# A change to a kernel

A Trainium2 kernel in Tile for eight cores. Each change is traced through the code before it is run; then its result is given, and at the end why.

## The inputs

From the reference program:

~~~python
D_MODEL = 1024
BATCH = 1
SEQ = 256
DEPTH = 1
CONV_DIM = D_MODEL
CONV_WIDTH = 3
N_HEADS = 16
HEAD_DIM = 64
ATTN_DIM = N_HEADS * HEAD_DIM
MOBA_BLOCK = 256
TOP_BLOCKS = 3
Q_CHUNK = 32
ROPE_THETA = 10000.0
IN_PROJ_DIM = 3 * CONV_DIM + 3 * ATTN_DIM + 2 * D_MODEL
N_EXPERTS = 32
TOP_K = 4
D_FF = D_MODEL
SWIGLU_LIMIT = 7.0
SWIGLU_ALPHA = 1.702
MOE_BLOCK = 128
EPS = 1e-5
kernel_name = "hybrid_gated_conv_moba_moe_block"
_drawn_inputs = setup_float32
def setup_float32(seed: int = 0) -> dict:
    key = jax.random.key(0)
    ks = jax.random.split(key, 16)
    f32 = jnp.float32
    nrm = lambda k, shape, fan_in: jax.random.normal(k, shape, f32) * (fan_in ** -0.5)
    return {
        "x": jax.random.normal(ks[0], (BATCH, SEQ, D_MODEL), f32),
        "norm_mix_g": 1.0 + 0.02 * jax.random.normal(ks[1], (D_MODEL,), f32),
        "w_in": nrm(ks[2], (D_MODEL, IN_PROJ_DIM), D_MODEL),
        "conv_w": nrm(ks[3], (CONV_WIDTH, CONV_DIM), CONV_WIDTH),
        "w_conv_out": nrm(ks[4], (CONV_DIM, D_MODEL), CONV_DIM),
        "w_attn_out": nrm(ks[5], (ATTN_DIM, D_MODEL), ATTN_DIM),
        "w_out": nrm(ks[6], (D_MODEL, D_MODEL), D_MODEL),
        "norm_ffn_g": 1.0 + 0.02 * jax.random.normal(ks[7], (D_MODEL,), f32),
        "router_w": nrm(ks[8], (D_MODEL, N_EXPERTS), D_MODEL),
        "router_b": 0.01 * jax.random.normal(ks[9], (N_EXPERTS,), f32),
        "w_gate_up": nrm(ks[10], (N_EXPERTS, D_MODEL, 2 * D_FF), D_MODEL),
        "b_gate_up": 0.02 * jax.random.normal(ks[11], (N_EXPERTS, 2 * D_FF), f32),
        "w_down": nrm(ks[12], (N_EXPERTS, D_FF, D_MODEL), D_FF),
        "b_down": 0.02 * jax.random.normal(ks[13], (N_EXPERTS, D_MODEL), f32),
        "norm_final_g": 1.0 + 0.02 * jax.random.normal(ks[14], (D_MODEL,), f32),
    }
def setup_float32(seed=0):
    import zlib
    import numpy as np
    out = dict(_drawn_inputs(seed))
    spreads = {}
    factors = {'b_gate_up': 5.658, 'b_down': 6.434, 'norm_final_g': 2.879}
    for name, (base, spread) in spreads.items():
        noise = np.random.default_rng([zlib.crc32(name.encode()), seed]).standard_normal(out[name].shape)
        drawn = base * np.exp(spread * noise) if base else spread * noise
        out[name] = __import__('jax').numpy.asarray(drawn.astype(out[name].dtype))
    for name, factor in factors.items():
        out[name] = (out[name] * factor).astype(out[name].dtype)
    return out
def setup_inputs():
    return {k: jnp.asarray(v).astype(jnp.bfloat16) for k, v in setup_float32(0).items()}
~~~

## The kernel

This version passes the check below. Lines that stand in the diff are not repeated here, as marked.

~~~python
import numpy as np
import ml_dtypes
import concourse.bass as bass
from concourse import mybir
BF = mybir.dt.bfloat16
F16 = mybir.dt.float16
F32 = mybir.dt.float32
AF = mybir.ActivationFunctionType
ALU = mybir.AluOpType
AX = mybir.AxisListType
GROUPS = [list(range(8))]
EPS = 1e-5
CAP = 64
RING = 56
DEPTH = 4
NGU = 64
NPIECE = 96
def input_shard_spec():
    sh = ("core_a", "core_b", "hbm")
    return {
        "w_in": (None, sh),
        "conv_w": (None, sh),
        "w_conv_out": (None, sh),
        "w_attn_out": (None, sh),
        "w_out": (sh, None),
        "w_gate_up": (sh, None, None),
        "b_gate_up": (sh, None),
        "w_down": (sh, None, None),
        "b_down": (sh, None),
    }
def _constants():
    p = np.arange(128)
    ident = np.eye(128)
    mask = np.where(p[None, :] <= p[:, None], 0.0, -1e30)
    cbf = np.concatenate([ident, mask, ident / 8], axis=1).astype(ml_dtypes.bfloat16)
    inv = (np.float32(10000.0) ** (-(np.arange(32, dtype=np.float32)) / np.float32(32))).astype(np.float32)
    ang = np.arange(256, dtype=np.float32)[None, :] * inv[p % 32][:, None]
    rot = np.zeros((128, 128))
    for m in range(128):
        if m % 64 < 32:
            rot[m + 32, m] = -1.0
        else:
            rot[m - 32, m] = 1.0
    crope = np.concatenate([rot, np.cos(ang), np.sin(ang)], axis=1).astype(np.float16)
    lower = (p[:, None] < p[None, :]).astype(np.float32)
    z = np.zeros((128, 240))
    z[p, 112 + p % 16] = 1.0
    iota = np.broadcast_to(np.arange(CAP), (128, CAP))
    m16 = (p[:, None] % 16 == p[None, :] % 16).astype(np.float32)
    c16 = np.concatenate([ident, lower, m16, z, iota], axis=1).astype(np.float16)
    blk = np.zeros((16, 1024 + 4 * CAP + 128))
    for c in range(16):
        blk[c, c * 64 : (c + 1) * 64] = 1.0
    for e in range(4):
        blk[e, 1024 + e * CAP : 1024 + (e + 1) * CAP] = 2.0
    for j in range(8):
        blk[j, 1280 + j * 16 : 1280 + (j + 1) * 16] = 1.0
    return cbf, crope, c16, blk.astype(np.float16)
def kernel(tc, ins, outs):
    nc = tc.nc
    out = outs[0]
    cbf_np, crope_np, c16_np, blk_np = _constants()
    cbf_d = nc.inline_tensor(cbf_np, "cbf_d")
    crope_d = nc.inline_tensor(crope_np, "crope_d")
    c16_d = nc.inline_tensor(c16_np, "c16_d")
    blk_d = nc.inline_tensor(blk_np, "blk_d")
    pid_v = nc.vector.partition_id()
    with (
        tc.sbuf_pool(name="wring", bufs=RING) as wpool,
        tc.sbuf_pool(name="keep", bufs=1) as keep,
    ):
        wdma = []
        def weight_piece(n):
            if n < NGU:
                e, k, half = n // 16, (n // 2) % 8, n % 2
                t = wpool.tile([128, 1024], BF, tag="w", name=f"wgu{n}")
                src = ins["w_gate_up"][e].rearrange("(p k) f -> p k f", k=8)[:, k, half * 1024 : (half + 1) * 1024]
            else:
                m = n - NGU
                cb, e, half = m // 8, (m // 2) % 4, m % 2
                t = wpool.tile([128, 4, 256], BF, tag="w", name=f"wd{n}")
                src = ins["w_down"][e].rearrange("(c p) f -> p c f", p=128)[
                    :, half * 4 : half * 4 + 4, cb * 256 : (cb + 1) * 256
                ]
            d = nc.sync.dma_start(out=t[:], in_=src)
            if len(wdma) >= DEPTH:
                tc.add_manual_dep(
                    d.ins,
                    wdma[-DEPTH].ins.name,
                    mybir.DependencyInfo(mybir.DependencyClass.Sync, mybir.DependencyReason.DATA),
                    reason="bounded queue",
                )
            wdma.append(d)
            return t
        pieces = {}
# ... lines 96 to 108 stand in the diff
        c16 = keep.tile([128, 128 * 3 + 240 + CAP], F16, name="c16")
        m32 = keep.tile([128, 128], F32, name="m32")
        blk = keep.tile([16, 1024 + 4 * CAP + 128], F16, name="blk")
        bgu = keep.tile([16, 4, 128], BF, name="bgu")
        bdn = keep.tile([4, 1024], BF, name="bdn")
        grow = keep.tile([8, 2, 128], BF, name="grow")
        gfb = keep.tile([128, 2, 128], F32, name="gfb")
        ones16 = keep.tile([128, 128], F16, name="ones16")
        ident16, lower16, m16c = c16[:, 0:128], c16[:, 128:256], c16[:, 256:384]
        zsel = c16[:, 384:624]
        iota16 = c16[:, 624 : 624 + CAP]
        nc.vector.memset(ones16[:], 1.0)
        epst = keep.tile([128, 1], F32, name="epst")
        dummy = keep.tile([128, 1], F32, name="dummy")
        nc.vector.memset(epst[:], EPS)
        nc.scalar.activation(out=dummy[:], in_=epst[:], func=AF.Sqrt)
        def rsqrt_mean(dst, src):
            nc.scalar.activation(out=dst, in_=src, func=AF.Sqrt, scale=1.0 / 1024, bias=epst[:])
            nc.vector.reciprocal(dst, dst)
        def preload(func, after):
            nc.scalar.activation(out=dummy[:], in_=after, func=func, scale=0.0, bias=epst[:])
# ... lines 130 to 135 stand in the diff
            X = [A.tile([128, 1024], BF, name=f"X{t}") for t in range(2)]
            for t in range(2):
# ... lines 138 to 154 stand in the diff
                nc.sync.dma_start(out=w[:], in_=ins[nm].rearrange("(p r) c -> p r c", r=8))
                WO[nm] = w
# ... lines 157 to 213 stand in the diff
                    zp[c // 2][:, c % 2, :],
                    lhsT=win[k][:, c * 128 : (c + 1) * 128],
                    rhs=xT[k][:],
                    start=(k == 0 and c % 2 == 0),
                    stop=(k == 7 and c % 2 == 1),
                )
            for k in range(6):
                for c in range(8):
                    zmm(k, c)
            for c in range(8):
                for k in (6, 7):
                    zmm(k, c)
                if c % 2 == 1:
                    i = c // 2
                    if i % 2 == 0:
# ... lines 229 to 236 stand in the diff
            U = A.tile([128, 258], F32, name="U")
            nc.vector.memset(U[:, 0:2], 0.0)
            qz = A.tile([128, 2, 256], F16, name="qz")
# ... lines 240 to 260 stand in the diff
            nc.vector.tensor_tensor(out=r2[:], in0=Zr[:], in1=sinb, op=ALU.mult)
            kT = A.tile([128, 256], F16, name="kT")
            for h in range(2):
                sl = slice(64 * h, 64 * h + 64)
# ... lines 265 to 274 stand in the diff
            )
# ... lines 276 to 360 stand in the diff
                    dps[t, f] = psum(f"d{t}{f}", [128, 512])
                    nc.tensor.matmul(
                        dps[t, f][:], lhsT=ident8, rhs=X[t][:, f * 512 : (f + 1) * 512], start=True, stop=False
                    )
            for t in range(2):
                for f in range(2):
                    fs = slice(f * 512, (f + 1) * 512)
                    nc.tensor.matmul(
                        dps[t, f][:], lhsT=m16[:, t * 128 : (t + 1) * 128], rhs=wout[:, fs], start=False, stop=True
                    )
                    if f == 0:
                        nc.vector.tensor_copy(PD[:, t, fs], dps[t, f][:])
# ... lines 373 to 379 stand in the diff
                    F[:],
                    lhsT=zsel[:, 112 - 16 * j : 240 - 16 * j],
                    rhs=RX[:, :, j * 128 : (j + 1) * 128],
                    start=(j == 0),
                    stop=(j == 7),
                )
            sf = A.tile([128, 2], F32, name="sf")
            jf = A.tile([128, 2, 128], F32, tag="y0", name="jf")
            nc.scalar.activation(out=jf[:, 0, :], in_=F[:, 0, :], func=AF.Square, accum_out=sf[:, 0:1])
            nc.scalar.activation(out=jf[:, 1, :], in_=F[:, 1, :], func=AF.Square, accum_out=sf[:, 1:2])
            nc.vector.tensor_copy(h32[:], F[:])
            sfp = psum("sfp", [128, 2])
            nc.tensor.matmul(sfp[:], lhsT=m32[:], rhs=sf[:], start=True, stop=True)
# ... lines 393 to 421 stand in the diff
            ex = A.tile([16, 2, 32], F32, name="ex")
            sw = A.tile([16, 2], F32, name="sw")
            W = A.tile([16, 2, 32], F32, name="W")
            for t in range(2):
                nc.vector.max(out=m8[:, t, :], in_=L[:, t, :])
            nc.vector.tensor_scalar_mul(nm[:], m8[:, :, 0], -1.0)
            for t in range(2):
                nc.scalar.activation(out=ex[:, t, :], in_=L[:, t, :], func=AF.Exp, bias=nm[:, t : t + 1])
                nc.vector.tensor_scalar(
                    out=mk[:, t, :], in0=L[:, t, :], scalar1=m8[:, t, 3:4], scalar2=None, op0=ALU.is_ge
                )
            for t in range(2):
                nc.vector.scalar_tensor_tensor(
                    out=ex[:, t, :],
                    in0=ex[:, t, :],
                    scalar=1.0,
                    in1=mk[:, t, :],
                    op0=ALU.mult,
                    op1=ALU.mult,
                    accum_out=sw[:, t : t + 1],
                )
# ... lines 443 to 455 stand in the diff
            wloc = WA[:, :, bass.ds(pid_v * 4, 4)]
            nc.vector.tensor_scalar(out=ml[:], in0=wloc, scalar1=0.0, scalar2=None, op0=ALU.is_gt)
            nc.vector.tensor_scalar_mul(wl[:], wloc, 0.5)
            pos = psum("pos", [128, 2, 4])
            nc.tensor.matmul(pos[:, 0, :], lhsT=lower16, rhs=ml[:, 0, :], start=True, stop=True)
            nc.tensor.matmul(pos[:, 1, :], lhsT=lower16, rhs=ml[:, 1, :], start=True, stop=False)
            nc.tensor.matmul(pos[:, 1, :], lhsT=ones16[:], rhs=ml[:, 0, :], start=False, stop=True)
            pm = A.tile([128, 2, 4], F32, name="pm")
            nc.vector.tensor_scalar(
                out=pm[:], in0=ml[:], scalar1=-4096.0, scalar2=4096.0, op0=ALU.mult, op1=ALU.add
            )
            nc.vector.tensor_add(pm[:], pm[:], pos[:])
            OH = [A.tile([128, 4, CAP], F16, name=f"OH{t}") for t in range(2)]
            OHW = A.tile([128, 2, 4, CAP], F16, tag="y1", name="OHW")
            for t in range(2):
                nc.vector.tensor_tensor(
                    out=OH[t][:],
                    in0=pm[:, t, :].unsqueeze(2).to_broadcast([128, 4, CAP]),
                    in1=iota16.unsqueeze(1).to_broadcast([128, 4, CAP]),
                    op=ALU.is_equal,
                )
            for t in range(2):
                nc.gpsimd.tensor_tensor(
                    out=OHW[:, t, :, :],
                    in0=OH[t][:],
                    in1=wl[:, t, :].unsqueeze(2).to_broadcast([128, 4, CAP]),
                    op=ALU.mult,
                )
            for k in range(8):
                xs = psum(f"xs{k}", [128, 4 * CAP])
                for t in range(2):
                    nc.tensor.matmul(
                        xs[:],
                        lhsT=HA[t][:, k::8],
                        rhs=OH[t][:].rearrange("p e s -> p (e s)"),
                        start=(t == 0),
                        stop=(t == 1),
                    )
                if k % 2 == 0:
                    nc.vector.tensor_copy(xsT[:, k, :], xs[:])
                else:
                    nc.scalar.copy(xsT[:, k, :], xs[:])
            for e in range(4):
                st = psum(f"st{e}", [CAP, 256], F16)
                for t in range(2):
                    nc.tensor.transpose(st[:, t * 128 : (t + 1) * 128], OHW[:, t, e, :], ident16)
                nc.scalar.copy(SelW[:, e, :], st[:])
        with (
            tc.sbuf_pool(name="ph2", bufs=2, reuse_waits="tile") as B,
            tc.psum_pool(name="ps2", bufs=1) as PS,
        ):
            aTs = []
            for e in range(4):
                G = PS.tile([128, 8, CAP], F32, tag="g", bufs=2, name=f"G{e}")
                Up = PS.tile([128, 8, CAP], F32, tag="u", bufs=2, name=f"U{e}")
                for half, dst in enumerate((G, Up)):
                    nc.tensor.matmul(
                        dst[:].rearrange("p c s -> p (c s)"),
                        lhsT=bgu[:, e, :],
                        rhs=blk[:, half * 512 : (half + 1) * 512],
                        start=True,
                        stop=False,
                    )
                for k in range(8):
                    for half, dst in enumerate((G, Up)):
                        w = pieces[e * 16 + 2 * k + half]
                        for c in range(8):
                            nc.tensor.matmul(
                                dst[:, c, :],
                                lhsT=w[:, c * 128 : (c + 1) * 128],
                                rhs=xsT[:, k, e * CAP : (e + 1) * CAP],
                                start=False,
                                stop=(k == 7 and c == 7),
                            )
                issue(RING + 16 * e, RING + 16 * (e + 1))
                g = B.tile([128, 8, CAP], F32, tag="g", name=f"g{e}")
                th = B.tile([128, 8, CAP], F32, tag="th", name=f"th{e}")
                u = B.tile([128, 8, CAP], F32, tag="u", name=f"u{e}")
                aT = B.tile([128, 8, CAP], F16, tag="aT", bufs=4, name=f"aT{e}")
                nc.vector.tensor_scalar_min(g[:], G[:], 7.0)
                nc.scalar.activation(out=th[:], in_=g[:], func=AF.Tanh, scale=0.851)
                nc.vector.tensor_scalar(out=u[:], in0=Up[:], scalar1=7.0, scalar2=-7.0, op0=ALU.min, op1=ALU.max)
                nc.vector.scalar_tensor_tensor(
                    out=g[:], in0=th[:], scalar=1.0, in1=g[:], op0=ALU.add, op1=ALU.mult
                )
                nc.vector.scalar_tensor_tensor(
                    out=aT[:], in0=u[:], scalar=1.0, in1=g[:], op0=ALU.add, op1=ALU.mult
                )
                aTs.append(aT)
            preload(AF.Sqrt, aTs[3][:, 0, 0:1])
            h16 = B.tile([128, 2, 128], F16, name="h16", bufs=1)
# ... lines 547 to 555 stand in the diff
                        lhsT=blk[0:4, 1024 + e * CAP : 1024 + (e + 1) * CAP],
                        rhs=bdn[:, cb * 256 : (cb + 1) * 256],
                        start=True,
                        stop=False,
                    )
                    for c in range(8):
                        w = pieces[NGU + cb * 8 + e * 2 + c // 4]
                        nc.tensor.matmul(
                            Yp[:], lhsT=aTs[e][:, c, :], rhs=w[:, c % 4, :], start=False, stop=(c == 7)
                        )
                    y16 = B.tile([CAP, 256], F16, tag="y16", name=f"y{cb}{e}")
                    if e % 2 == 0:
# ... lines 568 to 611 stand in the diff
~~~

## The check

Each version is built for the chip and then run in the instruction-level simulator with its race detector on. The run must end, and the outputs must be finite and agree with the reference within bounds. A version can fail by a data race, a semaphore race, a deadlock, NaN or inf, wrong values, a read of memory that it has not written, or a refusal by the build. The simulator fills memory that was never written with NaN and refuses most reads of bytes that still belong to an earlier tile. Tile gives a tile its slot at its first write; tiles of one tag take their slots in the order in which the code first writes them, while other ready work may be reordered; a deadlock over slots is found when the kernel is built.

## Change 1, to the kernel above

~~~diff
--- before.py
+++ after.py
@@ -96,13 +96,16 @@
         def issue(n0, n1):
             for n in range(n0, min(n1, NPIECE)):
                 pieces[n] = weight_piece(n)
-        def exchange(*specs):
-            with tc.collective(replica_groups=GROUPS, shared_outs=[s[0] for s in specs], sems=1) as cc:
-                inc = 0
-                for dst, src, kw in specs:
-                    inc += cc.remote_dma_broadcast_einops(dst, src, remote_sem=cc.sems[0], **kw)
-                cc.wait_inc(cc.sems[0], inc, acquire=[s[0] for s in specs])
+        def send(cc, sem, *specs):
+            inc = 0
+            for dst, src, kw in specs:
+                inc += cc.remote_dma_broadcast_einops(dst, src, remote_sem=cc.sems[sem], **kw)
+            cc.wait_inc(cc.sems[sem], inc, acquire=[s[0] for s in specs])
         HA = [keep.tile([128, 1024], F16, name=f"HA{t}") for t in range(2)]
+        ZR = keep.tile([128, 8, 256], F16, name="ZR")
+        PAA = keep.tile([128, 8, 2, 256], F16, name="PAA")
+        RX = keep.tile([128, 2, 1024], F16, name="RX")
+        WA = keep.tile([128, 2, 32], F32, name="WA")
         h32 = keep.tile([128, 2, 128], F32, name="h32")
         xsT = keep.tile([128, 8, 4 * CAP], F16, name="xsT")
         SelW = keep.tile([CAP, 4, 256], F16, name="SelW")
@@ -130,6 +133,11 @@
         with (
             tc.sbuf_pool(name="ph1", bufs=1) as A,
             tc.psum_pool(name="ps1", bufs=8) as PS,
+            tc.collective(
+                replica_groups=GROUPS,
+                shared_outs=[t[:] for t in (ZR, PAA, RX, HA[0], HA[1], WA)],
+                sems=5,
+            ) as cc,
         ):
             def psum(name, shape, dt=F32):
                 return PS.tile(shape, dt, tag="ps", name=name)
@@ -138,17 +146,17 @@
                 nc.sync.dma_start(out=X[t][:], in_=ins["x"][0, t * 128 : (t + 1) * 128, :])
             cbf = A.tile([128, 384], BF, name="cbf")
             ident_bf, mask_bf, ident8 = cbf[:, 0:128], cbf[:, 128:256], cbf[:, 256:384]
-            nc.scalar.dma_start(out=cbf[:], in_=cbf_d[:, :])
             gmix_b = A.tile([128, 8], BF, name="gmix_b")
-            nc.scalar.dma_start(out=gmix_b[:], in_=ins["norm_mix_g"].rearrange("(p k) -> p k", k=8))
+            nc.sync.dma_start(out=c16[:], in_=c16_d[:, :])
+            nc.sync.dma_start(out=gmix_b[:], in_=ins["norm_mix_g"].rearrange("(p k) -> p k", k=8))
             wins = [A.tile([128, 2, 1024], BF, tag=f"w{i}", name=f"win{i}") for i in range(4)]
             win = [wins[k // 2][:, k % 2, :] for k in range(8)]
             for k in range(8):
                 nc.sync.dma_start(out=win[k], in_=ins["w_in"].rearrange("(p k) f -> p k f", k=8)[:, k, :])
+            nc.sync.dma_start(out=cbf[:], in_=cbf_d[:, :])
             crope = A.tile([128, 640], F16, name="crope")
-            nc.scalar.dma_start(out=crope[:], in_=crope_d[:, :])
+            nc.sync.dma_start(out=crope[:], in_=crope_d[:, :])
             rot16, cos16, sin16 = crope[:, 0:128], crope[:, 128:384], crope[:, 384:640]
-            nc.scalar.dma_start(out=c16[:], in_=c16_d[:, :])
             WO = {}
             for nm in ("w_conv_out", "w_attn_out"):
                 w = A.tile([128, 8, 128], BF, name=nm + "_t")
@@ -157,57 +165,51 @@
             wout = A.tile([128, 1024], BF, name="wout")
             nc.sync.dma_start(out=wout[:], in_=ins["w_out"][:, :])
             cw_b = A.tile([128, 3], BF, name="cw_b")
+            rw_b = A.tile([128, 8, 32], BF, name="rw_b")
+            rb_b = A.tile([1, 32], BF, name="rb_b")
+            nc.gpsimd.dma_start(out=blk[:], in_=blk_d[:, :])
+            for i, nm in enumerate(("norm_ffn_g", "norm_final_g")):
+                nc.gpsimd.dma_start(out=grow[:, i, :], in_=ins[nm].rearrange("(j c) -> j c", j=8))
             nc.gpsimd.dma_start(out=cw_b[:], in_=ins["conv_w"].rearrange("t c -> c t"))
-            rw_b = A.tile([128, 8, 32], BF, name="rw_b")
             nc.gpsimd.dma_start(out=rw_b[:], in_=ins["router_w"].rearrange("(j c) e -> c j e", c=128))
-            rb_b = A.tile([1, 32], BF, name="rb_b")
             nc.gpsimd.dma_start(out=rb_b[:], in_=ins["router_b"].rearrange("(o e) -> o e", o=1))
-            nc.gpsimd.dma_start(out=blk[:], in_=blk_d[:, :])
             nc.gpsimd.dma_start(out=bgu[:], in_=ins["b_gate_up"].rearrange("e (c p) -> c e p", p=128))
             nc.gpsimd.dma_start(out=bdn[:], in_=ins["b_down"][:, :])
-            for i, nm in enumerate(("norm_ffn_g", "norm_final_g")):
-                nc.gpsimd.dma_start(out=grow[:, i, :], in_=ins[nm].rearrange("(j c) -> j c", j=8))
             issue(0, RING)
-            junk = [A.tile([128, 1024], BF, tag=f"j{t}", name=f"junk{t}") for t in range(2)]
-            ss = [A.tile([128, 1], F32, name=f"ss{t}") for t in range(2)]
-            nc.scalar.activation(out=junk[0][:], in_=X[0][:], func=AF.Square, accum_out=ss[0][:])
-            nc.vector.scalar_tensor_tensor(
-                out=junk[1][:], in0=X[1][:], scalar=1.0, in1=X[1][:], op0=ALU.mult, op1=ALU.mult, accum_out=ss[1][:]
-            )
+            junk = [A.tile([128, 512], BF, tag=f"r{h}", name=f"junk{h}") for h in range(2)]
+            xs16 = [A.tile([128, 1024], F16, tag=f"xs{t}", name=f"xs16{t}") for t in range(2)]
+            rstds = []
+            for t in range(2):
+                sa = A.tile([128, 1], F32, name=f"sa{t}")
+                sd = A.tile([128, 1], F32, name=f"sd{t}")
+                rstd = A.tile([128, 1], F32, name=f"rstd{t}")
+                nc.scalar.activation(out=junk[0][:], in_=X[t][:, 0:512], func=AF.Square, accum_out=sa[:])
+                nc.vector.scalar_tensor_tensor(
+                    out=junk[1][:],
+                    in0=X[t][:, 512:1024],
+                    scalar=1.0,
+                    in1=X[t][:, 512:1024],
+                    op0=ALU.mult,
+                    op1=ALU.mult,
+                    accum_out=sd[:],
+                )
+                nc.vector.tensor_add(sd[:], sd[:], sa[:])
+                rsqrt_mean(rstd[:], sd[:])
+                nc.vector.tensor_scalar_mul(xs16[t][:], X[t][:], rstd[:])
+                rstds.append(rstd)
+            preload(AF.Exp, rstds[1][:])
             gmix = A.tile([128, 8], F32, name="gmix")
             nc.vector.tensor_copy(gmix[:], gmix_b[:])
-            diag = []
-            rstds = []
-            for t in range(2):
-                rstd = A.tile([128, 1], F32, name=f"rstd{t}")
-                rhi = A.tile([128, 1], BF, name=f"rhi{t}")
-                rlo = A.tile([128, 1], F32, name=f"rlo{t}")
-                dg = A.tile([128, 2, 128], BF, name=f"diag{t}")
-                rsqrt_mean(rstd[:], ss[t][:])
-                rstds.append(rstd)
-                nc.vector.tensor_copy(rhi[:], rstd[:])
-                nc.vector.tensor_sub(rlo[:], rstd[:], rhi[:])
-                nc.vector.tensor_scalar_mul(dg[:, 0, :], ident_bf, rstd[:])
-                nc.vector.tensor_scalar_mul(dg[:, 1, :], ident_bf, rlo[:])
-                diag.append(dg)
             xT = [A.tile([128, 256], F16, name=f"xT{k}") for k in range(8)]
             for k in range(8):
-                xp = psum(f"xp{k}", [128, 256])
+                xp = psum(f"xp{k}", [128, 256], F16)
                 for t in range(2):
-                    for h in range(2):
-                        nc.tensor.matmul(
-                            xp[:, t * 128 : (t + 1) * 128],
-                            lhsT=X[t][:, k::8],
-                            rhs=diag[t][:, h, :],
-                            start=(h == 0),
-                            stop=(h == 1),
-                        )
+                    nc.tensor.transpose(xp[:, t * 128 : (t + 1) * 128], xs16[t][:, k::8], ident16)
                 if k % 2 == 0:
                     nc.vector.tensor_scalar_mul(xT[k][:], xp[:], gmix[:, k : k + 1])
                 else:
                     nc.scalar.activation(out=xT[k][:], in_=xp[:], func=AF.Copy, scale=gmix[:, k : k + 1])
-            preload(AF.Exp, rstds[1][:])
-            ZS = A.tile([128, 8, 256], F16, name="ZS")
+            ZS = A.tile([128, 8, 256], F16, tag="ZS", name="ZS")
             zp = [psum(f"z{i}", [128, 2, 256]) for i in range(4)]
             def zmm(k, c):
                 nc.tensor.matmul(
@@ -229,8 +231,7 @@
                         nc.vector.tensor_copy(ZS[:, 2 * i : 2 * i + 2, :], zp[i][:])
                     else:
                         nc.scalar.copy(ZS[:, 2 * i : 2 * i + 2, :], zp[i][:])
-            ZR = A.tile([128, 8, 256], F16, name="ZR")
-            exchange((ZR[:], ZS[:], dict(rearrange="R p S f -> S p R f")))
+            send(cc, 0, (ZR[:], ZS[:], dict(rearrange="R p S f -> S p R f")))
             cw = A.tile([128, 3], F32, name="cw")
             nc.vector.tensor_copy(cw[:], cw_b[:])
             nc.vector.tensor_copy(m32[:], m16c)
@@ -240,21 +241,35 @@
             nc.gpsimd.memset(qz[:], 0.0)
             vz = A.tile([128, 2, 2, 128], F16, name="vz")
             nc.gpsimd.memset(vz[:], 0.0)
-            rw = A.tile([128, 8, 32], F32, name="rw")
-            nc.gpsimd.tensor_copy(rw[:], rw_b[:])
+            oz = A.tile([128, 2, 128], F16, name="oz")
+            nc.gpsimd.memset(oz[:], 0.0)
+            for h in range(2):
+                nc.gpsimd.memset(oz[:, h, 64 * h : 64 * h + 64], 1.0)
             rb = A.tile([1, 32], F32, name="rb")
             nc.vector.tensor_copy(rb[:], rb_b[:])
             one32 = A.tile([1, 16], F32, name="one32")
             nc.vector.memset(one32[:], 1.0)
             id32 = A.tile([128, 128], F32, name="id32")
-            nc.vector.tensor_copy(id32[:], ident_bf)
+            nc.vector.tensor_copy(id32[:], ident16)
             gp = psum("gp", [128, 2, 128])
             nc.tensor.matmul(gp[:], lhsT=blk[0:8, 1280:1408], rhs=grow[:], start=True, stop=True)
             nc.scalar.copy(gfb[:], gp[:])
+            gtp = psum("gtp", [128, 8])
+            nc.tensor.matmul(gtp[:], lhsT=grow[:, 0, :], rhs=ident_bf[0:8, 0:8], start=True, stop=True)
+            gt = A.tile([128, 8], F32, name="gt")
+            nc.scalar.copy(gt[:], gtp[:])
+            rw = A.tile([128, 8, 32], F32, name="rw")
+            nc.gpsimd.tensor_tensor(
+                out=rw[:], in0=rw_b[:], in1=gt[:].unsqueeze(2).to_broadcast([128, 8, 32]), op=ALU.mult
+            )
+            rbp = psum("rbp", [16, 32])
+            nc.tensor.matmul(rbp[:], lhsT=one32[:], rhs=rb[:], start=True, stop=True)
+            rbb = A.tile([16, 32], F32, name="rbb")
+            nc.scalar.copy(rbb[:], rbp[:])
             Zr = psum("Zr", [128, 2, 256])
             nc.tensor.matmul(Zr[:], lhsT=rot16, rhs=ZR[:, 3:5, :], start=True, stop=True)
-            r1 = A.tile([128, 2, 256], F32, name="r1")
-            r2 = A.tile([128, 2, 256], F32, name="r2")
+            r1 = A.tile([128, 2, 256], F16, tag="r0", name="r1")
+            r2 = A.tile([128, 2, 256], F16, tag="r1", name="r2")
             cosb = cos16.unsqueeze(1).to_broadcast([128, 2, 256])
             sinb = sin16.unsqueeze(1).to_broadcast([128, 2, 256])
             nc.vector.tensor_tensor(out=r1[:], in0=ZR[:, 3:5, :], in1=cosb, op=ALU.mult)
@@ -265,10 +280,51 @@
                 nc.vector.tensor_add(qz[sl, h, :], r1[sl, 0, :], r2[sl, 0, :])
             nc.vector.tensor_add(kT[:], r1[:, 1, :], r2[:, 1, :])
             nc.gpsimd.tensor_mul(U[:, 2:258], ZR[:, 1, :], ZR[:, 2, :])
+            vp = psum("vp", [128, 2, 128], F16)
+            for t in range(2):
+                nc.tensor.transpose(vp[:, t, :], ZR[:, 5, t * 128 : (t + 1) * 128], ident16)
+            for h in range(2):
+                sl = slice(64 * h, 64 * h + 64)
+                nc.scalar.copy(vz[:, h, :, sl], vp[:, :, sl])
+            mx = A.tile([128, 2, 2], F32, name="mx")
+            nb = A.tile([128, 2, 2], F32, name="nb")
+            Pe = [A.tile([128, 384], F16, name=f"Pe{h}") for h in range(2)]
+            PT = [A.tile([128, 384], F16, name=f"PT{h}") for h in range(2)]
+            segs = (slice(0, 128), slice(128, 384))
+            S = []
+            for h in range(2):
+                s = psum(f"S{h}", [128, 384])
+                nc.tensor.matmul(s[:, 0:128], lhsT=qz[:, h, 0:128], rhs=kT[:, 0:128], start=True, stop=False)
+                nc.tensor.matmul(s[:, 0:128], lhsT=ident_bf, rhs=mask_bf, start=False, stop=True)
+                nc.tensor.matmul(s[:, 128:384], lhsT=qz[:, h, 128:256], rhs=kT[:, 0:256], start=True, stop=False)
+                nc.tensor.matmul(s[:, 256:384], lhsT=ident_bf, rhs=mask_bf, start=False, stop=True)
+                S.append(s)
+            for h in range(2):
+                for c in range(2):
+                    nc.vector.reduce_max(out=mx[:, h, c : c + 1], in_=S[h][:, segs[c]], axis=AX.X)
+                nc.vector.tensor_scalar_mul(nb[:, h, :], mx[:, h, :], -0.125)
+                for c in range(2):
+                    nc.scalar.activation(
+                        out=Pe[h][:, segs[c]], in_=S[h][:, segs[c]], func=AF.Exp, scale=0.125, bias=nb[:, h, c : c + 1]
+                    )
+            for h in range(2):
+                pt = psum(f"pt{h}", [128, 384], F16)
+                for b in range(3):
+                    nc.tensor.transpose(pt[:, b * 128 : (b + 1) * 128], Pe[h][:, b * 128 : (b + 1) * 128], ident16)
+                if h == 0:
+                    nc.vector.tensor_copy(PT[h][:], pt[:])
+                else:
+                    nc.scalar.copy(PT[h][:], pt[:])
+            AT = psum("AT", [128, 256])
+            SU = psum("SU", [128, 256])
+            for h in range(2):
+                for dst, wt in ((AT, lambda c: vz[:, h, c, :]), (SU, lambda c: oz[:, h, :])):
+                    nc.tensor.matmul(dst[:], lhsT=wt(0), rhs=PT[h][:, 0:256], start=(h == 0), stop=False)
+                    nc.tensor.matmul(dst[:, 128:256], lhsT=wt(1), rhs=PT[h][:, 256:384], start=False, stop=(h == 1))
             y0 = A.tile([128, 256], F32, tag="y0", name="y0")
             y1 = A.tile([128, 256], F32, tag="y1", name="y1")
-            y2 = A.tile([128, 256], F32, name="y2")
-            p16 = A.tile([128, 256], F16, name="p16")
+            y2 = A.tile([128, 256], F32, tag="w2", name="y2")
+            pa16 = A.tile([128, 2, 256], F16, name="pa16")
             nc.vector.tensor_scalar_mul(y0[:], U[:, 2:258], cw[:, 2:3])
             nc.vector.scalar_tensor_tensor(
                 out=y1[:], in0=U[:, 1:257], scalar=cw[:, 1:2], in1=y0[:], op0=ALU.mult, op1=ALU.add
@@ -276,85 +332,28 @@
             nc.vector.scalar_tensor_tensor(
                 out=y2[:], in0=U[:, 0:256], scalar=cw[:, 0:1], in1=y1[:], op0=ALU.mult, op1=ALU.add
             )
-            nc.vector.tensor_mul(p16[:], y2[:], ZR[:, 0, :])
-            PA = A.tile([128, 8, 256], F16, tag="w0", name="PA")
-            AA = A.tile([128, 8, 256], F16, tag="w1", name="AA")
-            agkw = dict(repeat="R (q r) f -> S (R q) r f", sizes=dict(q=16))
-            exchange((PA[:], p16[:], agkw))
-            vp = psum("vp", [128, 2, 128], F16)
-            for t in range(2):
-                nc.tensor.transpose(vp[:, t, :], ZR[:, 5, t * 128 : (t + 1) * 128], ident16)
-            for h in range(2):
-                sl = slice(64 * h, 64 * h + 64)
-                nc.scalar.copy(vz[:, h, :, sl], vp[:, :, sl])
-            mx = A.tile([128, 4], F32, name="mx")
-            nb = A.tile([128, 4], F32, name="nb")
-            sm = A.tile([128, 4], F32, name="sm")
-            ri = A.tile([128, 4], F32, name="ri")
-            Pe = [A.tile([128, 384], F32, name=f"Pe{h}") for h in range(2)]
-            Pn = [A.tile([128, 384], F16, name=f"Pn{h}") for h in range(2)]
-            PT = [A.tile([128, 384], F16, name=f"PT{h}") for h in range(2)]
-            S = []
-            segs = (slice(0, 128), slice(128, 384))
-            for h in range(2):
-                s = psum(f"S{h}", [128, 384])
-                nc.tensor.matmul(s[:, 0:128], lhsT=qz[:, h, 0:128], rhs=kT[:, 0:128], start=True, stop=False)
-                nc.tensor.matmul(s[:, 0:128], lhsT=ident_bf, rhs=mask_bf, start=False, stop=True)
-                nc.tensor.matmul(s[:, 128:384], lhsT=qz[:, h, 128:256], rhs=kT[:, 0:256], start=True, stop=False)
-                nc.tensor.matmul(s[:, 256:384], lhsT=ident_bf, rhs=mask_bf, start=False, stop=True)
-                S.append(s)
-                for c in range(2):
-                    nc.vector.reduce_max(out=mx[:, 2 * h + c : 2 * h + c + 1], in_=s[:, segs[c]], axis=AX.X)
-            nc.vector.tensor_scalar_mul(nb[:], mx[:], -0.125)
-            for h in range(2):
-                for c in range(2):
-                    i = 2 * h + c
-                    nc.scalar.activation(
-                        out=Pe[h][:, segs[c]],
-                        in_=S[h][:, segs[c]],
-                        func=AF.Exp,
-                        scale=0.125,
-                        bias=nb[:, i : i + 1],
-                        accum_out=sm[:, i : i + 1],
-                    )
-            nc.vector.reciprocal(ri[:], sm[:])
-            for h in range(2):
-                for c in range(2):
-                    i = 2 * h + c
-                    nc.vector.tensor_scalar_mul(Pn[h][:, segs[c]], Pe[h][:, segs[c]], ri[:, i : i + 1])
-                pt = psum(f"pt{h}", [128, 384], F16)
-                for b in range(3):
-                    nc.tensor.transpose(pt[:, b * 128 : (b + 1) * 128], Pn[h][:, b * 128 : (b + 1) * 128], ident16)
-                if h == 0:
-                    nc.vector.tensor_copy(PT[h][:], pt[:])
-                else:
-                    nc.scalar.copy(PT[h][:], pt[:])
-            AT = psum("AT", [128, 256])
-            nc.tensor.matmul(AT[:], lhsT=vz[:, 0, 0, :], rhs=PT[0][:, 0:256], start=True, stop=False)
-            nc.tensor.matmul(AT[:, 128:256], lhsT=vz[:, 0, 1, :], rhs=PT[0][:, 256:384], start=False, stop=False)
-            nc.tensor.matmul(AT[:], lhsT=vz[:, 1, 0, :], rhs=PT[1][:, 0:256], start=False, stop=False)
-            nc.tensor.matmul(AT[:, 128:256], lhsT=vz[:, 1, 1, :], rhs=PT[1][:, 256:384], start=False, stop=True)
-            a16 = A.tile([128, 256], F16, name="a16")
-            nc.vector.tensor_copy(a16[:], AT[:])
-            preload(AF.Sqrt, a16[:, 0:1])
-            exchange((AA[:], a16[:], agkw))
-            SG = A.tile([128, 2, 256], F32, tag="j0", name="SG")
-            SH = A.tile([128, 2, 256], F32, tag="j1", name="SH")
+            nc.vector.tensor_mul(pa16[:, 0, :], y2[:], ZR[:, 0, :])
+            sr = A.tile([128, 256], F32, tag="w3", name="sr")
+            nc.vector.reciprocal(sr[:], SU[:])
+            nc.vector.tensor_mul(pa16[:, 1, :], AT[:], sr[:])
+            preload(AF.Sqrt, pa16[:, 1, 0:1])
+            send(cc, 1, (PAA[:], pa16[:], dict(repeat="R (q r) b f -> S (R q) r b f", sizes=dict(q=16))))
+            SG = A.tile([128, 2, 256], F32, tag="w0", name="SG")
+            SH = A.tile([128, 2, 256], F32, tag="w1", name="SH")
             nc.scalar.activation(out=SH[:], in_=ZR[:, 6:8, :], func=AF.Tanh, scale=0.5)
             nc.gpsimd.tensor_scalar(out=SG[:], in0=SH[:], scalar1=0.5, scalar2=0.5, op0=ALU.mult, op1=ALU.add)
             Yb = []
-            for b, (nm, src) in enumerate((("w_conv_out", PA), ("w_attn_out", AA))):
+            for b, (nm, src) in enumerate((("w_conv_out", PAA[:, :, 0, :]), ("w_attn_out", PAA[:, :, 1, :]))):
                 y = psum(f"Y{b}", [128, 256])
                 for r in range(8):
                     nc.tensor.matmul(y[:], lhsT=WO[nm][:, r, :], rhs=src[:, r, :], start=(r == 0), stop=(r == 7))
                 Yb.append(y)
-            mt = [A.tile([128, 256], F32, name=f"mt{b}") for b in range(2)]
+            mt = [A.tile([128, 256], F32, tag=f"xs{b}", name=f"mt{b}") for b in range(2)]
             nc.vector.tensor_mul(mt[0][:], SG[:, 0, :], Yb[0][:])
             nc.vector.tensor_mul(mt[1][:], SG[:, 1, :], Yb[1][:])
             m16 = A.tile([128, 256], F16, name="m16")
             nc.vector.tensor_add(m16[:], mt[0][:], mt[1][:])
-            PD = A.tile([128, 2, 1024], F16, tag="w2", name="PD")
-            RX = A.tile([128, 2, 1024], F16, tag="w3", name="RX")
+            PD = A.tile([128, 2, 1024], F16, tag="ZS", name="PD")
             dps = {}
             for t in range(2):
                 for f in range(2):
@@ -373,7 +372,7 @@
                     else:
                         nc.scalar.copy(PD[:, t, fs], dps[t, f][:])
             a2akw = dict(rearrange="R (S q) t f -> S (R q) t f")
-            exchange((RX[:], PD[:], a2akw))
+            send(cc, 2, (RX[:], PD[:], a2akw))
             F = psum("F", [128, 2, 128])
             for j in range(8):
                 nc.tensor.matmul(
@@ -393,29 +392,30 @@
             rf = A.tile([128, 2], F32, name="rf")
             rsqrt_mean(rf[:], sfp[:])
             preload(AF.Exp, rf[:, 0:1])
-            hn = [A.tile([128, 128], F32, name=f"hn{t}") for t in range(2)]
             hn16 = A.tile([128, 2, 128], F16, name="hn16")
+            for t in range(2):
+                nc.vector.scalar_tensor_tensor(
+                    out=hn16[:, t, :], in0=h32[:, t, :], scalar=rf[:, t : t + 1], in1=gfb[:, 0, :], op0=ALU.mult, op1=ALU.mult
+                )
+            gkw = dict(repeat="R (j q) c -> S (R q) (j c)", sizes=dict(q=16))
+            send(cc, 3, *[(HA[t][:], hn16[:, t, :], gkw) for t in range(2)])
             hTp = psum("hTp", [128, 2, 128])
             hT = [A.tile([128, 128], F32, name=f"hT{t}") for t in range(2)]
-            for t in range(2):
-                nc.vector.scalar_tensor_tensor(
-                    out=hn[t][:], in0=h32[:, t, :], scalar=rf[:, t : t + 1], in1=gfb[:, 0, :], op0=ALU.mult, op1=ALU.mult
-                )
-                nc.tensor.transpose(hTp[:, t, :], hn[t][:], id32[:])
-                nc.scalar.copy(hn16[:, t, :], hn[t][:])
-            for t in range(2):
-                nc.vector.tensor_copy(hT[t][:], hTp[:, t, :])
-            gkw = dict(repeat="R (j q) c -> S (R q) (j c)", sizes=dict(q=16))
-            exchange(*[(HA[t][:], hn16[:, t, :], gkw) for t in range(2)])
             LP = psum("LP", [16, 2, 32])
-            for t in range(2):
-                nc.tensor.matmul(LP[:, t, :], lhsT=one32[:], rhs=rb[:], start=True, stop=False)
+            L = A.tile([16, 2, 32], F32, name="L")
+            for t in range(2):
+                nc.tensor.transpose(hTp[:, t, :], h32[:, t, :], id32[:])
+            nc.vector.tensor_copy(hT[0][:], hTp[:, 0, :])
+            nc.scalar.copy(hT[1][:], hTp[:, 1, :])
+            for t in range(2):
                 for j in range(8):
                     nc.tensor.matmul(
-                        LP[:, t, :], lhsT=hT[t][:, j * 16 : (j + 1) * 16], rhs=rw[:, j, :], start=False, stop=(j == 7)
+                        LP[:, t, :], lhsT=hT[t][:, j * 16 : (j + 1) * 16], rhs=rw[:, j, :], start=(j == 0), stop=(j == 7)
                     )
-            L = A.tile([16, 2, 32], F32, name="L")
-            nc.vector.tensor_copy(L[:], LP[:])
+            for t in range(2):
+                nc.vector.scalar_tensor_tensor(
+                    out=L[:, t, :], in0=LP[:, t, :], scalar=rf[0:16, t : t + 1], in1=rbb[:], op0=ALU.mult, op1=ALU.add
+                )
             m8 = A.tile([16, 2, 8], F32, name="m8")
             nm = A.tile([16, 2], F32, name="nm")
             mk = A.tile([16, 2, 32], F32, name="mk")
@@ -443,13 +443,14 @@
             nc.vector.reciprocal(sw[:], sw[:])
             for t in range(2):
                 nc.vector.tensor_scalar_mul(W[:, t, :], ex[:, t, :], sw[:, t : t + 1])
-            WA = A.tile([128, 2, 32], F32, name="WA")
-            exchange(
+            send(
+                cc,
+                4,
                 (
                     WA[:].rearrange("p t e -> p (t e)"),
                     W[:].rearrange("p t e -> p (t e)"),
                     dict(repeat="R q f -> S (R q) f"),
-                )
+                ),
             )
             ml = A.tile([128, 2, 4], F16, name="ml")
             wl = A.tile([128, 2, 4], F32, name="wl")
@@ -547,9 +548,15 @@
             nc.gpsimd.tensor_copy(h16[:], h32[:])
             F = PS.tile([128, 2, 128], F32, tag="g", bufs=2, name="Fo")
             nc.tensor.matmul(F[:], lhsT=ident16, rhs=h16[:], start=True, stop=False)
-            for cb in range(4):
-                accs = [PS.tile([128, 256], F32, tag=f"acc{t}", name=f"acc{cb}{t}") for t in range(2)]
-                for e in range(4):
+            RC = [[B.tile([128, 256], F16, bufs=1, name=f"RC{cb}{t}") for t in range(2)] for cb in range(4)]
+            FR = [B.tile([128, 1024], BF, name=f"FR{t}", bufs=1) for t in range(2)]
+            with tc.collective(
+                replica_groups=GROUPS,
+                shared_outs=[t[:] for r in RC for t in r] + [t[:] for t in FR],
+                sems=6,
+            ) as cc:
+                accs, y16s = {}, {}
+                def down(cb, e):
                     Yp = PS.tile([CAP, 256], F32, tag="y", bufs=2, name=f"Yp{cb}{e}")
                     nc.tensor.matmul(
                         Yp[:],
@@ -568,44 +575,60 @@
                         nc.scalar.copy(y16[:], Yp[:])
                     else:
                         nc.vector.tensor_copy(y16[:], Yp[:])
+                    y16s[cb, e] = y16
+                def combine(cb, e):
+                    if e == 0:
+                        accs[cb] = [PS.tile([128, 256], F32, tag=f"acc{t}", name=f"acc{cb}{t}") for t in range(2)]
                     for t in range(2):
                         nc.tensor.matmul(
-                            accs[t][:],
+                            accs[cb][t][:],
                             lhsT=SelW[:, e, t * 128 : (t + 1) * 128],
-                            rhs=y16[:],
+                            rhs=y16s[cb, e][:],
                             start=(e == 0),
                             stop=(e == 3),
                         )
-                PO = [B.tile([128, 256], F16, tag=f"PO{t}", name=f"PO{cb}{t}") for t in range(2)]
-                RC = [B.tile([128, 256], F16, tag=f"RC{t}", name=f"RC{cb}{t}") for t in range(2)]
-                nc.vector.tensor_copy(PO[0][:], accs[0][:])
-                nc.scalar.copy(PO[1][:], accs[1][:])
-                exchange(*[(RC[t][:], PO[t][:], dict(rearrange="R (S q) f -> S (R q) f")) for t in range(2)])
+                    if e == 3:
+                        PO = [B.tile([128, 256], F16, tag=f"PO{t}", name=f"PO{cb}{t}") for t in range(2)]
+                        nc.vector.tensor_copy(PO[0][:], accs[cb][0][:])
+                        nc.scalar.copy(PO[1][:], accs[cb][1][:])
+                        send(cc, cb, *[(RC[cb][t][:], PO[t][:], dict(rearrange="R (S q) f -> S (R q) f")) for t in range(2)])
+                def total(cb):
+                    for t in range(2):
+                        for jj in range(2):
+                            j = 2 * cb + jj
+                            nc.tensor.matmul(
+                                F[:, t, :],
+                                lhsT=zsel[:, 112 - 16 * j : 240 - 16 * j],
+                                rhs=RC[cb][t][:, jj * 128 : (jj + 1) * 128],
+                                start=False,
+                                stop=(j == 7 and t == 1),
+                            )
+                steps = [(cb, e) for cb in range(4) for e in range(4)]
+                for i, (cb, e) in enumerate(steps):
+                    down(cb, e)
+                    if i > 0:
+                        combine(*steps[i - 1])
+                    if e == 3 and cb > 0:
+                        total(cb - 1)
+                combine(3, 3)
+                total(3)
+                sf = B.tile([128, 2], F32, name="sf")
+                jf = [B.tile([128, 128], F32, name=f"jf{t}") for t in range(2)]
+                Fg = B.tile([128, 2, 128], F32, name="Fg")
                 for t in range(2):
-                    for jj in range(2):
-                        j = 2 * cb + jj
-                        nc.tensor.matmul(
-                            F[:, t, :],
-                            lhsT=zsel[:, 112 - 16 * j : 240 - 16 * j],
-                            rhs=RC[t][:, jj * 128 : (jj + 1) * 128],
-                            start=False,
-                            stop=(j == 7 and t == 1),
-                        )
-            sf = B.tile([128, 2], F32, name="sf")
-            jf = B.tile([128, 2, 128], F32, name="jf")
-            for t in range(2):
-                nc.scalar.activation(out=jf[:, t, :], in_=F[:, t, :], func=AF.Square, accum_out=sf[:, t : t + 1])
-            sfp = PS.tile([128, 2], F32, tag="u", bufs=2, name="sfpo")
-            nc.tensor.matmul(sfp[:], lhsT=m32[:], rhs=sf[:], start=True, stop=True)
-            rf = B.tile([128, 2], F32, name="rf")
-            rsqrt_mean(rf[:], sfp[:])
-            of = [B.tile([128, 128], BF, name=f"of{t}") for t in range(2)]
-            FR = [B.tile([128, 1024], BF, name=f"FR{t}", bufs=1) for t in range(2)]
-            for t in range(2):
-                nc.vector.scalar_tensor_tensor(
-                    out=of[t][:], in0=F[:, t, :], scalar=rf[:, t : t + 1], in1=gfb[:, 1, :], op0=ALU.mult, op1=ALU.mult
-                )
-            exchange(*[(FR[t][:], of[t][:], gkw) for t in range(2)])
-            for t in range(2):
-                eng = nc.sync if t == 0 else nc.scalar
-                eng.dma_start(out=out[0, t * 128 : (t + 1) * 128, :], in_=FR[t][:])
+                    nc.scalar.activation(out=jf[t][:], in_=F[:, t, :], func=AF.Square, accum_out=sf[:, t : t + 1])
+                nc.vector.tensor_tensor(
+                    out=Fg[:], in0=F[:], in1=gfb[:, 1, :].unsqueeze(1).to_broadcast([128, 2, 128]), op=ALU.mult
+                )
+                sfp = PS.tile([128, 2], F32, tag="u", bufs=2, name="sfpo")
+                nc.tensor.matmul(sfp[:], lhsT=m32[:], rhs=sf[:], start=True, stop=True)
+                rf = B.tile([128, 2], F32, name="rf")
+                rsqrt_mean(rf[:], sfp[:])
+                of = [B.tile([128, 128], BF, name=f"of{t}") for t in range(2)]
+                nc.vector.tensor_scalar_mul(of[0][:], Fg[:, 0, :], rf[:, 0:1])
+                nc.scalar.activation(out=of[1][:], in_=Fg[:, 1, :], func=AF.Copy, scale=rf[:, 1:2])
+                for t in range(2):
+                    send(cc, 4 + t, (FR[t][:], of[t][:], gkw))
+                for t in range(2):
+                    eng = nc.sync if t == 0 else nc.scalar
+                    eng.dma_start(out=out[0, t * 128 : (t + 1) * 128, :], in_=FR[t][:])
~~~

### Trace

1. Hunks in order.
- `exchange` becomes `send` on an open `cc`. ZR, PAA, RX and WA move to `keep`.
- `tc.collective(... sems=5)` wraps phase 1.
- The DMAs for c16, gmix_b, cbf and crope move to sync; the gpsimd DMAs are reordered.
- The sums of squares are split over tags r0/r1. xs16 (tags xs0/xs1) replaces the diag matmuls, and xp becomes F16.
- ZS gets tag ZS and send 0. New: oz, gt, rw scaled by gt, rbb; r1/r2 become F16.
- Attention moves up: Pe is F16, and SU holds row sums. pa16 is sent once on sem 1.
- SG/SH/y2/sr use tags w0..w3, mt uses xs0/xs1, PD uses ZS.
- Sends 2, 3 and 4. The router reads raw h32, scaled by rf afterwards.
- Phase 2: a collective with six sems, eight RC tiles, and a pipelined down/combine/total; the tail is rewritten with Fg.

2. SBUF space, since `keep` grows. Tags follow `name`, otherwise `HA` with `bufs=1` could not hold two live tiles. Small tiles are padded to 32 B.
- wring: 56 × 2048 = 114688.
- keep: HA 4096, ZR 4096, PAA 8192, RX 4096, WA 256, h32 1024, xsT 4096, SelW 2048, c16 1376, m32 512, blk 2816, bgu 1024, bdn 2048, grow 512, gfb 1024, ones16 256, two small 64 = 37536.
- ph1, loads: X 4096, cbf 768, gmix_b 32, w0..w3 16384, crope 1280, WO 4096, wout 2048, cw_b/rw_b/rb_b 608 = 29312.
- r0/r1 2048, xs 4096, sa/sd/rstd 192, gmix 32, xT 4096, ZS 4096 bring 43872.
- cw 32, U 1056, qz 1024, vz 1024, oz 512, rb 128, one32 64, id32 512, gt 32, rw 1024, rbb 128, kT 512, mx/nb 64 bring 49984.
- Pe 1536, PT 1536, y0/y1 2048, pa16 1024, m16 512, sf/rf 64, hn16 512, hT 1024 bring 58240.
- L, m8, nm, mk, ex, sw, W 1152; ml/wl/pm 96; OH 1024 bring 60512.
The total is 212736 B. The Trainium skill's SBUF page gives 224 KiB less 16 KiB of scratch, 212992 B. It fits by 256 B, with no unseen tile in the count. Phase 2 is smaller: g/th/u 12288, aT 4096, RC 4096, FR 4096, and under 10 KiB more.

3. Shared tags in ph1. Does an earlier tile outlive the later one's first write?
- w0..w3: the last read of win is `zmm(7, c)`. y2, sr, SG and SH derive from ZR or SU, downstream of ZS, which needs all of zmm.
- r0/r1: junk is 1024 B and so is `[128,2,256]` F16; junk is never read again.
- xs0/xs1: the last read of xs16 is the `xp` transpose; mt comes after Yb.
- ZS: PD overwrites 4096 B that send 0 reads as its source. PD's slot waits for the release, which depends on all accessors, the send included. PD's inputs depend on m16, after send 1.
- y0 to jf and y1 to OHW: 1024 B each, unchanged.
No cycle: each later tile depends on the earlier one, never the reverse.

4. Input norm. sa comes from ScalarE and sd from VectorE; `tensor_add(sd, sd, sa)` joins the two halves of 512. `xs16[t][:, k::8]` takes columns p*8+k, matching gmix_b's `(p k)`. Are F16 transposes into one bank safe? The Trainium skill's PSUM page says a 2-byte transpose writes slot pairs as words and clears the bank's bits but not its data. Both runs are 128 even elements, starting at bytes 0 and 256, and nothing accumulates there, so both halves stand. c16 is loaded before ident16 is read.

5. Attention. Pe's columns 0:128 are q0..127 by k0..127; 128:256 are q128..255 by k0..127; 256:384 are q128..255 by k128..255. So `PT[h][:, 0:256]` holds keys 0..127 for all queries, and 256:384 the rest for the later queries. AT and SU sit in two banks. At h=0 `start=True` covers all 256 columns; h=0 block 1, h=1 block 0 and h=1 block 1 add. Could SU be zero, giving inf? `oz[:, h, 64h:64h+64] = 1.0` fills output partitions 0..63 from head 0 and 64..127 from head 1. Each row's maximum gives exp(0)=1, so SU is at least about 1. `tensor_mul(pa16[:, 1, :], AT, sr)` has one PSUM input. Normalising after the product is the same algebra.

6. The merged exchange. pa16 is `[128, 2, 256]`; `R (q r) b f -> S (R q) r b f` with q=16 gives `[128, 8, 2, 256]`, PAA's shape. `PAA[:, :, 0, :][:, r, :]` is the convolution half, row p*8+r, matching WO's `(p r) c`. Both halves of pa16 are written before the send.

7. Router. `gtp = grow[:, 0, :].T @ ident_bf[0:8, 0:8]` gives gt[c, j] = g[j*128+c], matching rw_b's `c j e`. GpSimd reads gt from SBUF, not PSUM. hT column j*16+q pairs with `rw[:, j, :]`. rf is equal over partitions of one p%16 because m32 sums them, so `rf[0:16, t]` is token q's scale, and rbb adds the bias unscaled. L equals the old logits. LP for t=1 starts after t=0 has finished, so clearing the bank's bits loses nothing. hT is copied out of one hTp bank by two engines; Tile serialises a same-bank pair.

8. PSUM slots in ph1: eight, one tag. First writes run z0..3, gp, gtp, rbp, Zr, vp, S0, S1, pt0, pt1, AT, SU, Y0, Y1, d00..d11, F. S0 and S1 release after exp; AT and SU stay open with at most two pt. The four d tiles plus Y0/Y1 are six. No wait needs a ninth.

9. Semaphores. Phase 1 uses sems 0..4 once each; send 3 sums two specs into one wait. Phase 2 uses cb = 0..3 and 4+t = 4, 5 of six. Within each collective no semaphore carries two rounds, so there increments of one round cannot meet another's wait. Each shared output is written once per peer and read after `wait_inc(..., acquire=...)`. The ready handshake's internals are left out; every core has the same order of sends.

10. Phase 2 pipeline.
- i=0: down(0,0). i=1: down(0,1), combine(0,0). y16 has two slots: down(i) needs the slot of i-2, read by combine(i-2) one trip earlier.
- i=4: down(1,0), combine(0,3), send on sem 0. i=7: total(0). i=15: down(3,3), combine(3,2), total(2). Then combine(3,3), total(3).
- acc{t} has one slot: combine(cb,0) follows the PO copies of cb-1. PO has two slots; RC has eight separate tiles.
- F stays in one g bank; its only `start=True` is the ident16 matmul, and `stop` comes at j=7, t=1. Banks: g 2, u 2, y 2, acc 2 = 8.
A possible suspicion was a read of RC before its data: total(cb) follows the send of cb by three trips, and the acquire orders it anyway.

11. Tail. Fg = F × gfb, then rf per partition, on VectorE for t=0 and ScalarE for t=1: the old product. Square and Fg read one F bank from two engines; Tile orders them. FR is written by peers and waited for on sems 4 and 5 before the output DMA.

12. Values: xs16, r1/r2 and Pe gain fp16 roundings near 5e-4 on order-one data. Router arithmetic stays fp32, though its input shifts slightly; a close top-4 pair could flip, a small risk.

13. No fault is certain. The riskiest new access is PD over ZS while send 0 may still read it, closed by the slot release, which covers every accessor; next is the 256 B of SBUF margin. The forecast is a pass.

Verdict before the run: it passes the check (chance of passing: 75 in 100).

### Result

The version passed the check.

## Why change 1 passed

A near version was refused by the build:

~~~text
ValueError: Not enough space for pool "ph1" with 67.09375 kb per partition, max_allocated=0 in MemoryType.SB. There was 59.1875 kb per partition left
Pool allocated at kernel.py:156
~~~

From that version to this one (the hunks that bear on the fault; one other is left out):

~~~diff
--- before.py
+++ after.py
@@ -177,6 +177,6 @@
             nc.gpsimd.dma_start(out=bdn[:], in_=ins["b_down"][:, :])
             issue(0, RING)
-            junk = [A.tile([128, 512], BF, tag=f"j{h}", name=f"junk{h}") for h in range(2)]
-            xs16 = [A.tile([128, 1024], F16, name=f"xs16{t}") for t in range(2)]
+            junk = [A.tile([128, 512], BF, tag=f"r{h}", name=f"junk{h}") for h in range(2)]
+            xs16 = [A.tile([128, 1024], F16, tag=f"xs{t}", name=f"xs16{t}") for t in range(2)]
             rstds = []
             for t in range(2):
@@ -269,6 +269,6 @@
             Zr = psum("Zr", [128, 2, 256])
             nc.tensor.matmul(Zr[:], lhsT=rot16, rhs=ZR[:, 3:5, :], start=True, stop=True)
-            r1 = A.tile([128, 2, 256], F16, name="r1")
-            r2 = A.tile([128, 2, 256], F16, name="r2")
+            r1 = A.tile([128, 2, 256], F16, tag="r0", name="r1")
+            r2 = A.tile([128, 2, 256], F16, tag="r1", name="r2")
             cosb = cos16.unsqueeze(1).to_broadcast([128, 2, 256])
             sinb = sin16.unsqueeze(1).to_broadcast([128, 2, 256])
@@ -324,5 +324,5 @@
             y0 = A.tile([128, 256], F32, tag="y0", name="y0")
             y1 = A.tile([128, 256], F32, tag="y1", name="y1")
-            y2 = A.tile([128, 256], F32, name="y2")
+            y2 = A.tile([128, 256], F32, tag="w2", name="y2")
             pa16 = A.tile([128, 2, 256], F16, name="pa16")
             nc.vector.tensor_scalar_mul(y0[:], U[:, 2:258], cw[:, 2:3])
@@ -334,11 +334,11 @@
             )
             nc.vector.tensor_mul(pa16[:, 0, :], y2[:], ZR[:, 0, :])
-            sr = A.tile([128, 256], F32, name="sr")
+            sr = A.tile([128, 256], F32, tag="w3", name="sr")
             nc.vector.reciprocal(sr[:], SU[:])
             nc.vector.tensor_mul(pa16[:, 1, :], AT[:], sr[:])
             preload(AF.Sqrt, pa16[:, 1, 0:1])
             send(cc, 1, (PAA[:], pa16[:], dict(repeat="R (q r) b f -> S (R q) r b f", sizes=dict(q=16))))
-            SG = A.tile([128, 2, 256], F32, tag="j0", name="SG")
-            SH = A.tile([128, 2, 256], F32, tag="j1", name="SH")
+            SG = A.tile([128, 2, 256], F32, tag="w0", name="SG")
+            SH = A.tile([128, 2, 256], F32, tag="w1", name="SH")
             nc.scalar.activation(out=SH[:], in_=ZR[:, 6:8, :], func=AF.Tanh, scale=0.5)
             nc.gpsimd.tensor_scalar(out=SG[:], in0=SH[:], scalar1=0.5, scalar2=0.5, op0=ALU.mult, op1=ALU.add)
@@ -349,10 +349,10 @@
                     nc.tensor.matmul(y[:], lhsT=WO[nm][:, r, :], rhs=src[:, r, :], start=(r == 0), stop=(r == 7))
                 Yb.append(y)
-            mt = [A.tile([128, 256], F32, name=f"mt{b}") for b in range(2)]
+            mt = [A.tile([128, 256], F32, tag=f"xs{b}", name=f"mt{b}") for b in range(2)]
             nc.vector.tensor_mul(mt[0][:], SG[:, 0, :], Yb[0][:])
             nc.vector.tensor_mul(mt[1][:], SG[:, 1, :], Yb[1][:])
             m16 = A.tile([128, 256], F16, name="m16")
             nc.vector.tensor_add(m16[:], mt[0][:], mt[1][:])
-            PD = A.tile([128, 2, 1024], F16, tag="w2", name="PD")
+            PD = A.tile([128, 2, 1024], F16, tag="ZS", name="PD")
             dps = {}
             for t in range(2):
~~~

SBUF space was the nearest risk. The message gives the deciding rule: pool "ph1" must fit what the other pools leave. The near version asked for 67.09375 KiB, 68704 B, where 59.1875 KiB, 60608 B, was left.

Tiles of one tag share slots sized to the largest, so the retagging removes bytes:
- SG and SH at 2048 B each no longer keep `tag="j0"` and `tag="j1"` alive. They take `tag="w0"` and `tag="w1"`, while junk shares `tag=f"r{h}"` with r1 and r2: 4096 B.
- `tag="w2"` for y2 and `tag="w3"` for sr: 1024 B each.
- `tag=f"xs{b}"` for the two mt tiles: 2048 B.

That is 8192 B, and 68704 − 8192 = 60512 B, so the pool fits with 96 B to spare. PD's move from w2 to ZS saves nothing; y2 now uses w2.

The sharing is safe in data: r1, r2, y2, sr, SG and SH derive from ZR, hence from all of `zmm`, and mt follows Yb. PD's slot waits for the release of ZS, which depends on every accessor, the send included.

On a chip. No chip run of this version is shown, and a pass in the simulator leaves that open.

The trace in hindsight. Step 2 decided it: its 60512 B for ph1 agrees exactly with the message less the 8192 B saved.

- Step 2, "It fits by 256 B", is false: the message leaves 60608 B, so the margin is 96 B. The other 160 B are not in the printed tiles. Step 13 repeats "256 B".
- Step 10, "total(cb) follows the send of cb by three trips", holds for cb 0 to 2 only: `total(3)` directly follows `combine(3, 3)`. The acquire still orders it.

Step 8's list of first writes is incomplete: xp0 to xp7 come before z0, and sfp, hTp, LP, pos, the xs and the st tiles come after F. The pass shows that the build found no deadlock over those slots either.

Step 9's handshake rested on left-out internals. The pass settles, for the simulator, the slot order in step 3 and the possible top-4 flip in step 12.

To carry over. When a change moves buffers into a long-lived pool, add up each pool by tag in bytes, counting a shared tag once at its largest tile times its `bufs`. Then check that no accessor of an earlier tile on a shared tag waits for a later one that needs its slot; the slot release orders the rest of the accesses that Tile sees.
